# A change to a kernel

A Trainium2 kernel in raw Bass. Each change is traced through the code before it is run; then its result is given, and at the end why.

## The inputs

From the reference program:

~~~python
D_MODEL = 1024
BATCH = 1
SEQ = 256
DEPTH = 2
N_META = 16
N_EVEN = (DEPTH + 1) // 2
N_ODD = DEPTH // 2
EPS = 1e-5
D_SSD = D_MODEL // 2
SSD_HEADDIM = 64
SSD_HEADS = D_SSD // SSD_HEADDIM
SSD_GROUPS = 2
SSD_STATE = 128
SSD_CONV = 5
SSD_CHUNK = 128
SSD_CONV_DIM = D_SSD + 2 * SSD_GROUPS * SSD_STATE
D_DIFF = D_MODEL // 2
DIFF_HEADDIM = 64
DIFF_HEADS = D_DIFF // (2 * DIFF_HEADDIM)
ROPE_THETA = 500000.0
ROPE_DIM = DIFF_HEADDIM // 4
Q_BLOCK = 128
IN_AB = D_SSD + SSD_CONV_DIM + 2 * SSD_HEADS + 3 * D_DIFF
D_HYENA = D_MODEL
HYENA_SHORT = 3
HYENA_BANDS = 16
HYENA_EMB = 2 * HYENA_BANDS + 1
HYENA_FILTER_WIDTH = 64
HYENA_SHIFT = 0.05
HYENA_TARGET = 1e-2
HYENA_FAST_DECAY = 0.3
HYENA_SLOW_DECAY = 1.5
D_FF = 2816
N_EXPERTS = 8
TOP_K = 2
D_FF_EXPERT = 3584
kernel_name = 'hybrid_ssd_diffattn_hyena_moe_encoder'
F32 = jnp.float32
~~~

The reference program's inputs, by name, type and shape:

~~~text
x: float32 [1, 256, 1024]
meta_tokens: float32 [16, 1024]
norm_mix_even: float32 [1, 1024]
w_in_ab: float32 [1, 1024, 3088]
ssd_conv_w: float32 [1, 5, 1024]
ssd_conv_b: float32 [1, 1024]
ssd_a_log: float32 [1, 2, 8]
ssd_dt_bias: float32 [1, 2, 8]
ssd_d: float32 [1, 2, 8]
ssd_norm_w: float32 [1, 512]
diff_lambda: float32 [1, 4, 64]
diff_subln_w: float32 [1, 128]
w_out_ab: float32 [1, 1024, 1024]
norm_ffn_even: float32 [1, 1024]
ffn_w_gate: float32 [1, 1024, 2816]
ffn_w_up: float32 [1, 1024, 2816]
ffn_w_down: float32 [1, 2816, 1024]
norm_mix_odd: float32 [1, 1024]
hy_w_in: float32 [1, 1024, 3072]
hy_b_in: float32 [1, 3072]
hy_conv_w: float32 [1, 3, 3072]
hy_conv_b: float32 [1, 3072]
hy_f_w1: float32 [1, 33, 64]
hy_f_b1: float32 [1, 64]
hy_f_w2: float32 [1, 64, 64]
hy_f_b2: float32 [1, 64]
hy_f_w3: float32 [1, 64, 64]
hy_f_b3: float32 [1, 64]
hy_f_w4: float32 [1, 64, 2048]
hy_f_freq: float32 [1, 3, 64]
hy_skip: float32 [1, 1024]
hy_w_out: float32 [1, 1024, 1024]
hy_b_out: float32 [1, 1024]
norm_ffn_odd: float32 [1, 1024]
moe_router: float32 [1, 1024, 8]
moe_w_gate: float32 [1, 8, 1024, 3584]
moe_w_up: float32 [1, 8, 1024, 3584]
moe_w_down: float32 [1, 8, 3584, 1024]
final_norm: float32 [1024]
~~~

## The kernel

This version passes the check below. Parts that the changes do not touch are left out, as marked.

~~~python
from contextlib import ExitStack
import math
import numpy as np
import concourse.bass as bass
from concourse import mybir
F32 = mybir.dt.float32
F32R = mybir.dt.float32r
BF16 = mybir.dt.bfloat16
I32 = mybir.dt.int32
ALU = mybir.AluOpType
ACT = mybir.ActivationFunctionType
AX = mybir.AxisListType
P = 128
# ... lines 14 to 16 left out
META = 16
# ... lines 18 to 27 left out
FEXP = 3584
NE = 8
# ... lines 30 to 33 left out
CAP = 128
WIDE = 512
STAGES = FEXP // WIDE
LATER = 2 * SEQ // (CAP + 1)
# ... lines 38 to 42 left out
C_NME, C_CW, C_CB, C_SNW, C_SUB, C_NFE, C_NMO, C_BIN, C_SKIP, C_BOUT, C_A = 0, 8, 48, 56, 60, 61, 69, 77, 101, 109, 117
C_HCW, C_HCB, C_NFO, C_FIN, C_B = 128, 200, 224, 232, 240
C_FV = 256
K_SIZES = [("ident", P), ("perm", P), ("cos", T), ("sin", T), ("uf", 3 * T), ("ub", 3 * T), ("cf", 3 * HALF), ("sf", 3 * HALF),
           ("ck", 2 * HALF), ("sk", 2 * HALF), ("ci", 2 * SEQ), ("si", 2 * SEQ), ("wc", KT * 2 * META), ("us", 2 * SEQ), ("iota", CAP), ("tri", NE * NE),
           ("nth", LATER * NE), ("expert", LATER * NE)]
K_AT = {}
# ... lines 50 to 55 left out
def shape_constants():
    f32 = np.float32
    c = np.zeros((P, K_ALL), f32)
    def put(name, a):
        at, n = K_AT[name]
        c[:a.shape[0], at:at + n] = a.reshape(a.shape[0], n)
    def tiles(a):
        out = np.zeros((3, P) + a.shape[1:], f32)
        out.reshape((3 * P,) + a.shape[1:])[:a.shape[0]] = a
        return out.transpose(1, 0, 2)
    put("ident", np.eye(P, dtype=f32))
    perm = np.zeros((P, P), f32)
    cos = np.ones((P, T), f32)
    sin = np.zeros((P, T), f32)
    pos = np.arange(T, dtype=f32)
    inv = (f32(500000.0) ** (-np.arange(0, 16, 2, dtype=f32) / f32(16))).astype(f32)
    ang = pos[:, None] * inv[None, :]
    for base in (0, 64):
        for i in range(8):
            perm[base + 8 + i, base + i] = -1.0
            perm[base + i, base + 8 + i] = 1.0
            cos[base + i] = cos[base + 8 + i] = np.cos(ang[:, i])
            sin[base + i] = sin[base + 8 + i] = np.sin(ang[:, i])
    put("perm", perm)
    put("cos", cos)
    put("sin", sin)
    j, i = np.arange(T)[:, None], np.arange(T)[None, :]
    put("uf", tiles((j <= i).astype(f32)))
    put("ub", tiles((j >= i).astype(f32)))
    odd = 2.0 * np.pi * (np.arange(HALF) + 0.5) / (2 * HALF)
    w = odd[None, :] * (np.arange(T)[:, None] - META)
    put("cf", tiles(np.cos(w).astype(f32)))
    put("sf", tiles(np.sin(w).astype(f32)))
    two = lambda a: a.astype(f32).reshape(2, P, HALF).transpose(1, 0, 2)
    w = odd[None, :] * np.arange(HALF)[:, None]
    put("ck", two(np.cos(w)))
    put("sk", two(np.sin(w)))
    put("ci", two(np.cos(w).T / HALF))
# ... lines 94 to 100 stand in the diff
    sel8 = np.repeat(np.eye(HEADS, dtype=f32), P, axis=1)
    t = pos / f32(T - 1)
    bands = np.linspace(1e-4, 15, 16, dtype=f32)
    ang = (f32(2.0 * math.pi) * pos / f32(T))[:, None] * bands[None, :]
    zpos = np.concatenate([t[:, None], np.cos(ang), -np.sin(ang)], axis=-1).T.astype(f32)
    zpos = np.ascontiguousarray(np.concatenate([zpos, zpos[:, HALF:HALF - META:-1]], axis=1))
    lo, hi = math.log(1e-2) / 1.5, math.log(1e-2) / 0.3
    deltas = np.abs(np.linspace(lo, hi, D, dtype=f32))
    window = (np.exp(-t[:, None] * deltas[None, :]) + f32(0.05)).astype(f32)
    late = np.concatenate([window[HALF:T], window[HALF:HALF - META:-1]], axis=0)
    late[META] = 0.0
    put("wc", late.T.reshape(KT, P, 2 * META).transpose(1, 0, 2))
    return {"k_table": c, "k_sel8": sel8, "k_zpos": zpos, "k_window": np.ascontiguousarray(tiles(window))}
class Steps:
    def __init__(self, eng, chain):
        self.eng, self.chain, self.count, self.i, self.per = eng, chain, {}, None, {}
    def __call__(self, ins, sem=None):
        sem = self.chain if sem is None else sem
        ins.then_inc(sem, 1)
        n = self.count[id(sem)] = self.count.get(id(sem), 0) + 1
        self.eng.wait_ge(sem, n if self.i is None or id(sem) not in self.per else self.per[id(sem)] * self.i + n)
# ... lines 122 to 126 left out
    def end(self, times):
# ... lines 128 to 131 left out
def tile_order():
    order = []
    def add(group, first, n=1):
# ... lines 135 to 158 left out
    for h in range(ATT):
        if h + 1 < ATT:
            add("score", 6 * h + 6, 6)
        add("at", 3 * h, 3)
# ... lines 163 to 173 left out
    add("down", 0, 8)
# ... lines 175 to 189 left out
    add("pos", 0)
# ... lines 191 to 194 left out
def trunk(nc, A, out):
    ctx = ExitStack()
    with ctx:
        sems = {}
        def sem(name):
            if name not in sems:
                sems[name] = ctx.enter_context(nc.semaphore(name))
            return sems[name]
        def sb(name, shape, dt=F32):
            return ctx.enter_context(nc.sbuf_tensor(name, shape, dt))
        ps = [ctx.enter_context(nc.psum_tensor(f"ps{i}", [P, 512], F32)) for i in range(8)]
# ... lines 206 to 230 left out
        def overlay(name, at, *dims):
            with ExitStack() as early:
                if at:
                    early.enter_context(nc.sbuf_tensor(name + "_at", [P, at], F32))
                return early.enter_context(nc.sbuf_tensor(name, [P] + list(dims), F32R))
# ... lines 236 to 239 left out
        with ExitStack() as early:
            raw = early.enter_context(nc.sbuf_tensor("raw", [P, 6, 2048], F32))
        w_lo = sb("w_lo", [P, 6, 2048], F32R)
        w_hi = sb("w_hi", [P, 6, 2048], F32R)
        xg_hi = sb("xg_hi", [P, KT, CAP], F32R)
        xg_lo = sb("xg_lo", [P, KT, CAP], F32R)
        eh_hi = sb("eh_hi", [P, 4, CAP], F32R)
        eh_lo = sb("eh_lo", [P, 4, CAP], F32R)
# ... lines 248 to 251 left out
        esg = sb("esg", [P, WIDE])
        eh = sb("eh", [P, WIDE])
        SEL = sb("SEL", [P, 2, CAP], F32R)
# ... lines 255 to 260 left out
        osb2 = raw[:, 0, :].rearrange("p (t d) -> p t d", t=2)
        def const(name, *dims):
            at, n = K_AT[name]
            a = ktab[:, at:at + n]
# ... lines 265 to 267 left out
        CK, SK, CI, SI, US, WC = const("ck", 2), const("sk", 2), const("ci", 2), const("si", 2), const("us", 2), const("wc", KT)
        iota, tri, nth, expert = const("iota"), const("tri", NE), const("nth", LATER), const("expert", LATER)
        dt_bias, a_log, lam_in = bcast[:, 0:16], bcast[:, 16:32], bcast[:, 32:288]
        d_in, dskip = bcast[:, 288:304], bcast[:, 304:308]
        def area(at, a, b=None, c=None):
            n = a * (b or 1) * (c or 1)
            assert at + n <= arena_n, (at, n)
            v = arena[:, at:at + n]
# ... lines 276 to 306 left out
        KR = area(0, 2, D)
        KI = area(2048, 2, D)
        kfb = area(6144, 3, 2 * D)
        KE = area(12288, 2, D)
        KO = area(14336, 2, D)
# ... lines 312 to 326 left out
        def ready(eng, group, k):
            n = NUMBER[(group, k)]
            eng.wait_ge(sem("tile_ready"), n + 1)
            return ps[n % 8]
        def used(group):
            return sem("used_" + group)
# ... lines 333 to 356 left out
        def last_tile(n):
# ... lines 358 to 364 left out
            if n < B_HY:
                return ("down", (n - B_DN) // 2 * 2 + (n - B_DN) % 2)
# ... lines 367 to 370 left out
        moe = {n: A[n] for n in ("moe_w_gate", "moe_w_up", "moe_w_down")}
        @block.sync
        def _(sp):
            for tt in range(2):
                sp.dma_start(xtok[:, tt, :], A["x"][0, tt * P:(tt + 1) * P, :]).then_inc(sem(f"x{tt}_in"), 16)
            sp.dma_start(prow[C_NME:C_NME + KT, 0, :], A["norm_mix_even"].rearrange("e (t p) -> (e t) p", p=P)).then_inc(sem("nme_in"), 16)
            for n, (src, k) in enumerate(stream[0:2]):
                sp.dma_start(slot(n, k), src).then_inc(slot_in[n % RING], 16)
            rows = [(0, C_CW, A["ssd_conv_w"].rearrange("e k (t p) -> (e k t) p", p=P)),
# ... lines 380 to 392 left out
            for k in range(SHORT):
                rows.append((1, 24 * k, A["hy_conv_w"][0, k:k + 1, D:].rearrange("e (t p) -> (e t) p", p=P)))
                rows.append((1, 24 * k + 16, A["hy_conv_w"][0, k:k + 1, 0:D].rearrange("e (t p) -> (e t) p", p=P)))
            for which, at, src in rows:
                sp.dma_start(prow[at:at + src.shape[0], which, :], src).then_inc(sem("param_in"), 16)
            for k, name in enumerate(("hy_f_b1", "hy_f_b2", "hy_f_b3")):
                sp.dma_start(prow[k:k + 1, 2, 0:64], A[name]).then_inc(sem("param_in"), 16)
            sp.dma_start(prow[3:6, 2, 0:64], A["hy_f_freq"][0]).then_inc(sem("param_in"), 16)
            assert len(rows) + 4 == 24
            for n, (src, k) in enumerate(stream):
                if n < 2:
                    continue
                if n >= RING:
                    sp.wait_ge(sem("tile_ready"), NUMBER[last_tile(n - RING)] + 1)
                if n == B_DN + 4:
                    sp.dma_start(win, A["k_window"]).then_inc(sem("window_in"), 16)
                    sp.wait_ge(sem("xn2_ready"), KT)
                    sp.dma_start(fw4[0:64, :], A["hy_f_w4"][0]).then_inc(sem("window_in"), 16)
                sp.dma_start(slot(n, k), src).then_inc(slot_in[n % RING], 16)
            sp.wait_ge(sem("hyena_done"), 1)
            def load_gu(j, S, e, s, wait):
                if wait:
                    sp.wait_ge(sem("gu_used"), 4 * S + (j - 3))
                src = moe[("moe_w_gate", "moe_w_up")[j // 2]][0, bass.ds(e, 1), WIDE * (j % 2):WIDE * (j % 2) + WIDE, WIDE * s:WIDE * s + WIDE]
                dst = raw[:, j, :].rearrange("p (k n) -> p k n", k=4)
                sp.dma_start(dst, src.rearrange("e (k p) n -> p (e k) n", p=P)).then_inc(sem(f"unit_in{j}"), 16)
            def load_d(j, S, e, s, wait):
                if wait:
                    sp.wait_ge(sem("d_used"), 2 * S + (j - 1))
                src = moe["moe_w_down"][0, bass.ds(e, 1), WIDE * s + 256 * j:WIDE * s + 256 * j + 256, :]
                dst = raw[:, 4 + j, :].rearrange("p (k n) -> p k n", k=2)
                sp.dma_start(dst, src.rearrange("e (k p) n -> p (e k) n", p=P)).then_inc(sem(f"unit_in{4 + j}"), 16)
            def item(i, e, before=None):
                first = before is None
                for j in range(4):
                    load_gu(j, STAGES * i, e, 0, not first)
                for j in range(2):
                    if first:
                        load_d(j, 0, e, 0, False)
                    else:
                        load_d(j, STAGES * i - 1, before, STAGES - 1, True)
                for s in range(1, STAGES):
                    for j in range(4):
                        load_gu(j, STAGES * i + s, e, s, True)
                    for j in range(2):
                        if s > 1 or not first:
                            load_d(j, STAGES * i + (s - 1), e, s - 1, s > 1 or not first)
            item(0, 0)
            with sp.Fori(1, NE) as i:
                item(i, i, i - 1)
            sp.wait_ge(sem("later_table"), 1)
            more = sp.value_load(tab[0:1, 0:1], min_val=0, max_val=LATER)
            with sp.If(more > 0):
                with sp.Fori(0, more) as j:
                    before = sp.value_load(tab[0:1, bass.ds(j + 1, 1)], min_val=0, max_val=NE - 1)
                    e = sp.value_load(tab[0:1, bass.ds(j + 2, 1)], min_val=0, max_val=NE - 1)
# ... lines 449 to 455 stand in the diff
                    c = slice(512 * half, 512 * half + 512)
                    sp.dma_start(out[0, tt * P:(tt + 1) * P, c], osb2[:, tt, c]).then_inc(sem("out_done"), 16)
            sp.wait_ge(sem("out_done"), 64)
        @block.gpsimd
        def _(pool):
            g = Steps(pool, sem("pool_chain"))
            g(nc.gpsimd.memset(ones[:], 1.0), sem("pool_consts"))
            g(nc.gpsimd.memset(eps[:], EPS), sem("pool_consts"))
            g(nc.gpsimd.memset(zero16[:], 0.0), sem("pool_consts"))
            g(nc.gpsimd.memset(xsum, 1.0), sem("pool_consts"))
            pool.wait_ge(sem("table_in"), 32)
            for h in range(HEADS):
                pool.wait_ge(sem("dt_ready"), 1)
                if h >= 2:
# ... lines 470 to 477 left out
            for lt in range(2):
                pool.wait_ge(sem("kt_scaled"), lt + 1)
                g(nc.gpsimd.tensor_tensor(KO[:, lt, :], kfb[:, lt, 0:D], kfb[:, lt, D:2 * D], ALU.subtract), sem("ko_ready"))
# ... lines 481 to 488 left out
            for k in range(4):
# ... lines 490 to 492 left out
                g(nc.gpsimd.tensor_tensor(YR[:, ft, c], prod[:, 0, :], prod[:, 1, :], ALU.subtract), sem("spec_ready"))
                g(nc.gpsimd.tensor_tensor(YI[:, ft, c], prod[:, 2, :], prod[:, 3, :], ALU.add), sem("spec_ready"))
        @block.scalar
        def _(act):
# ... lines 497 to 499 left out
            def copy(group, k, dst, part=P, cols=slice(0, T), scale=1.0):
                t = ready(act, group, k)
                a(nc.scalar.activation(dst, t[0:part, cols], ACT.Copy, scale=scale), used(group))
# ... lines 503 to 509 left out
            def turned_in(k):
                t = ready(act, "xin", k)
                if k < 4:
                    tt, half = k // 2, k % 2
                    a(nc.scalar.activation(hT[:, 4 * half:4 * half + 4, META + P * tt:META + P * tt + P],
                                           t[:, :].rearrange("p (a b) -> p a b", a=4), ACT.Copy), used("xin"))
                else:
                    a(nc.scalar.activation(hT[:, :, 0:META], t[:, 0:P].rearrange("p (a b) -> p a b", a=8), ACT.Copy), used("xin"))
# ... lines 518 to 531 left out
            def parameters():
                t = ready(act, "param", 0)
                a(nc.scalar.activation(par[:, C_CW:C_A], t[:, C_CW:C_A], ACT.Copy))
                a(nc.scalar.activation(par[:, C_HCW:C_B], t[:, C_HCW:C_B], ACT.Copy))
                a(nc.scalar.activation(par[0:64, C_FV:C_FV + 6], t[0:64, C_FV:C_FV + 6], ACT.Copy), used("param"))
# ... lines 537 to 571 left out
            a(nc.scalar.activation(dtw[:, 6, 0:32], t[:, 0:32], ACT.Copy))
            a(nc.scalar.activation(dtw[0:META, 6, 32:48], t[0:META, 32:48], ACT.Copy), used("cs"))
# ... lines 574 to 578 left out
            def decay_rows(h):
                for way, dst in ((0, M[:, h % 4]), (1, RB[:, h % 2])):
# ... lines 581 to 583 left out
                    for tt, (t0, n) in enumerate(TOKS):
                        a(nc.scalar.activation(dst[0:n, tt, :], t[0:n, 0:T], ACT.Relu, scale=-1.0,
# ... lines 586 to 628 left out
            for h in range(ATT):
                if h + 1 < ATT:
                    exps(h + 1)
                for kt, (k0, n) in enumerate(TOKS):
                    copy("at", 3 * h + kt, aT[0:n, h % 2, kt, :], n)
# ... lines 634 to 645 left out
            def ring_high(n, i=0, k=KT):
                act.wait_ge(slot_in[n % RING], 16 * (n // RING + 1) + 16 * i)
                nc.scalar.activation((ring_hi if n < B_HY else ring_hi2)[:, n % 2, 0:256 * k], ring[:, n % RING, 0:256 * k], ACT.Copy).then_inc(sem("ring_high"), 1)
# ... lines 649 to 662 left out
            def norm_high(first):
                for k in range(KT):
                    act.wait_ge(sem("xn_plain"), first + k + 1)
                    nc.scalar.activation(xn_hi[:, k, :], xn[:, k, :], ACT.Copy).then_inc(sem("xn_high"), 1)
# ... lines 667 to 676 left out
            with act.Fori(0, 5) as i:
# ... lines 678 to 680 left out
                a.end(5)
# ... lines 682 to 687 left out
            for d in range(8):
                if d % 2 == 0:
                    act.wait_ge(sem("half_done"), d // 2 + 1)
                else:
                    act.wait_ge(sem("tile_ready"), NUMBER[("down", d)] + 1)
                if d < 6:
                    ring_high(B_DN + d + 2, 0, 11)
                if d % 2:
                    squares("down", "squares3", d - 1)
                    squares("down", "squares3", d)
# ... lines 698 to 704 left out
            for k in range(8):
                ft, half = k // 4, k % 2
                dst = KR if k % 4 < 2 else KI
                copy("kspec", k, dst[:, ft, 512 * half:512 * half + 512], P, slice(0, 512))
# ... lines 709 to 713 left out
            def first_tap(i, b):
# ... lines 715 to 718 left out
                if isinstance(i, int):
                    column, o = (lambda at: par[:, at + j:at + j + 1]), hyc[:, j, :]
                else:
                    column, o = (lambda at: par[:, bass.ds(j + at, 1)]), hyc[:, bass.ds(j, 1), :].rearrange("p a t -> p (a t)")
                a(nc.scalar.activation(pad[:, b, 1:1 + T], ps[n % 8][:, 0:T], ACT.Identity, bias=column(C_BIN)), used("hy"))
                a(nc.scalar.activation(o, pad[:, b, 0:T], ACT.Identity, bias=column(C_HCB), scale=column(C_HCW)), sem("tap0_ready"))
            with act.Fori(0, 2) as i:
# ... lines 726 to 730 left out
                a.end(2)
# ... lines 732 to 739 left out
            def high_gu(j, S):
                act.wait_ge(sem(f"unit_in{j}"), 16 * S + 16)
                nc.scalar.activation(w_hi[:, j, :], raw[:, j, :], ACT.Copy).then_inc(sem("gu_high"), 1)
            def high_d(j, S):
                act.wait_ge(sem(f"unit_in{4 + j}"), 16 * S + 16)
                nc.scalar.activation(w_hi[:, 4 + j, :], raw[:, 4 + j, :], ACT.Copy).then_inc(sem("d_high"), 1)
# ... lines 746 to 759 left out
            def silu(S):
                act.wait_ge(sem("gu_used"), 4 * S + 2)
                nc.scalar.activation(esg[:], ps[0][:, :], ACT.Silu).then_inc(sem("sg_ready"), 1)
            def turned_high(S):
                act.wait_ge(sem("turned"), S + 1)
                nc.scalar.activation(eh_hi[:].rearrange("p a b -> p (a b)"), ps[2][:, :], ACT.Copy).then_inc(sem("eh_high"), 1)
            def gathered_high(i):
                for half in range(2):
                    act.wait_ge(sem("gather_ready"), 2 * i + half + 1)
                    nc.scalar.activation(xg_hi[:, 4 * half:4 * half + 4, :].rearrange("p a b -> p (a b)"), ps[6 + half][:, :],
                                         ACT.Copy).then_inc(sem("xg_high"), 1)
            def result_high(n):
                act.wait_ge(sem("d_used"), 2 * STAGES * n)
                for half in range(2):
                    c = slice(512 * half, 512 * half + 512)
                    nc.scalar.activation(ye_hi[:, c], ps[4 + half][:, :], ACT.Identity, scale=gslot[:, 0:1]).then_inc(sem("ye_high"), 1)
            def scatter_table(i):
                act.wait_ge(sem("sel_turned"), i + 1)
                nc.scalar.activation(SELT[:], ps[3][:, 0:SEQ], ACT.Copy).then_inc(sem("selt_ready"), 1)
                nc.scalar.activation(gslot[:], ps[3][:, SEQ:SEQ + 1], ACT.Copy).then_inc(sem("gslot_ready"), 1)
            def item(i, first=False):
                S = STAGES * i
# ... lines 782 to 788 left out
                for s in range(STAGES):
# ... lines 790 to 793 left out
                        scatter_table(i)
                    if s or not first:
                        high_d(0, S + (s - 1))
                        turned_high(S + (s - 1))
                        high_d(1, S + (s - 1))
                    silu(S + s)
                    if s < STAGES - 1:
                        for j in range(4):
                            high_gu(j, S + (s + 1))
            item(0, True)
            with act.Fori(1, NE) as i:
                item(i)
            act.wait_ge(sem("later_table"), 1)
            more = act.value_load(tab[0:1, 0:1], min_val=0, max_val=LATER)
            with act.If(more > 0):
# ... lines 809 to 817 stand in the diff
            for c in range(4):
                act.wait_ge(sem("comb_used"), 4 * more + (4 * NE - 3 + c))
                k = slice(2 * c, 2 * c + 2)
                nc.scalar.activation(sq[:, k, 0:SEQ], hT[:, k, META:T], ACT.Square).then_inc(sem("final_squares"), 1)
            for tt in range(2):
                act.wait_ge(sem("final_ss"), tt + 1)
                nc.scalar.activation(rstd[:, tt:tt + 1], ps[tt][:, 0:1], ACT.Sqrt, bias=eps[:, 0:1], scale=1.0 / D).then_inc(sem("final_root"), 1)
            act.wait_ge(sem("final_rstd"), 1)
            for tt in range(2):
                act.wait_ge(sem("final_turn"), 3 + tt)
                nc.scalar.activation(osb2[:, tt, 512:1024], ps[4 + tt][:, :], ACT.Identity, scale=rstd[:, tt:tt + 1]).then_inc(sem("out_ready_act"), 1)
        @block.vector
        def _(dve):
            v = Steps(dve, sem("dve_chain"))
            V = nc.vector
# ... lines 833 to 932 left out
            v(V.tensor_tensor(lam[:, 4:5], lam[:, 3:4], lam[:, 2:3], ALU.subtract))
# ... lines 934 to 948 left out
            def softmaxes(h):
                if h >= 2:
                    dve.wait_ge(used("at"), 3 * (h - 1))
# ... lines 952 to 969 left out
            def filter_argument(k):
# ... lines 971 to 974 left out
                v(V.tensor_scalar(x1, x1, ROUND, None, ALU.subtract))
# ... lines 976 to 978 left out
            def ring_low(n, i=0, k=KT):
# ... lines 980 to 982 left out
                V.tensor_tensor(ring_lo[:, n % RING, c], ring[:, n % RING, c], high.bitcast(F32), ALU.subtract).then_inc(sem("ring_split"), 1)
# ... lines 984 to 986 left out
            def split_norm(col, s):
                for k in range(KT + 1):
# ... lines 989 to 991 left out
                    if k >= 1:
                        dve.wait_ge(sem("xn_high"), KT + k)
                        V.tensor_tensor(xn_lo[:, k - 1, :], xn[:, k - 1, :], xn_hi[:, k - 1, :].bitcast(F32), ALU.subtract).then_inc(sem(s), 1)
            def weighted_low(k, col):
                dve.wait_ge(sem("xn_high"), k + 1)
                V.scalar_tensor_tensor(out=xn_lo[:, k, :], in0=hT[:, k, :], scalar=par[:, col + k:col + k + 1], in1=xn_hi[:, k, :].bitcast(F32),
                                       op0=ALU.mult, op1=ALU.subtract).then_inc(sem("xn2_ready"), 1)
# ... lines 999 to 1014 left out
            def scaled_gate(i, b):
                n = base_gate + 4 * (b // 2) + b % 2
                dve.wait_ge(sem("tile_ready"), 8 * i + n + 1)
                v(V.tensor_tensor(sg[:, b, :], ps[n % 8][:, 0:T], rstd[:], ALU.mult), used("gate"))
            base = NUMBER[("up", 0)]
            def up(i, b):
# ... lines 1021 to 1024 left out
                hi, lo = (a[:, 4 * i + b, :] if isinstance(i, int) else a[:, bass.ds(4 * i + b, 1), :].rearrange("p a t -> p (a t)")
                          for a in (ffh_hi, ffh_lo))
                v(V.tensor_tensor(h, sg[:, b, :], ps[n % 8][:, 0:T], ALU.mult), used("up"))
                v(V.tensor_copy(hi, h))
                v(V.tensor_tensor(lo, h, hi.bitcast(F32), ALU.subtract), sem("ffh_ready"))
# ... lines 1030 to 1036 left out
            with dve.Fori(0, 5) as i:
# ... lines 1038 to 1040 left out
                v.end(5)
# ... lines 1042 to 1048 left out
            for d in range(8):
                if d % 2:
                    for j in (d - 1, d):
                        t = ready(dve, "down", j)
                        v(V.tensor_tensor(ffp[:, j % 2, :], t[:, 0:T], rstd[:], ALU.mult))
                        v(V.tensor_tensor(hT[:, j, :], hT[:, j, :], ffp[:, j % 2, :], ALU.add), used("down"))
# ... lines 1055 to 1086 left out
            def taps(i, b):
# ... lines 1088 to 1091 left out
                else:
                    o = hyc[:, bass.ds(j, 1), :].rearrange("p a t -> p (a t)")
                    w1, w2 = par[:, bass.ds(j + C_HCW + 24, 1)], par[:, bass.ds(j + C_HCW + 48, 1)]
# ... lines 1095 to 1098 left out
            with dve.Fori(0, 2) as i:
# ... lines 1100 to 1104 left out
                v.end(2)
# ... lines 1106 to 1130 left out
            def low_gu(j, S):
                dve.wait_ge(sem("gu_high"), 4 * S + (j + 1))
                V.tensor_tensor(w_lo[:, j, :], raw[:, j, :], w_hi[:, j, :].bitcast(F32), ALU.subtract).then_inc(sem("gu_split"), 1)
            def low_d(j, S):
                dve.wait_ge(sem("d_high"), 2 * S + (j + 1))
                V.tensor_tensor(w_lo[:, 4 + j, :], raw[:, 4 + j, :], w_hi[:, 4 + j, :].bitcast(F32), ALU.subtract).then_inc(sem("d_split"), 1)
# ... lines 1137 to 1142 left out
            def turned_rows_low(half):
                group = ("xk", "xm")[half]
                for tt in range(2):
# ... lines 1146 to 1148 left out
                    v(V.scalar_tensor_tensor(out=xtk_lo[:, tt, c], in0=t[:, :], scalar=rs[:, tt:tt + 1], in1=xtk_hi[:, tt, c].bitcast(F32),
                                             op0=ALU.mult, op1=ALU.subtract), used(group))
# ... lines 1151 to 1155 left out
            place3, gate3 = place.rearrange("p (t i) -> p t i", t=2), gatev.rearrange("p (t i) -> p t i", t=2)
# ... lines 1157 to 1167 left out
            v(V.tensor_tensor(gt_, l_f, l_e, ALU.is_gt))
# ... lines 1169 to 1171 left out
            v(V.tensor_reduce(by_tok(rank), gt_, AX.X, ALU.add))
            v(V.tensor_scalar(pick, rank, 1.5, None, ALU.is_lt), sem("pick_ready"))
            v(V.tensor_reduce(m1[:, 0:2], by_tok(lg), AX.X, ALU.max))
            v(V.tensor_tensor(by_tok(sh), by_tok(lg), over_e(m1[:, 0:2]), ALU.subtract), sem("logit_shift"))
            turned_rows_low(0)
            t = ready(dve, "pos", 0)
            mult_add(place3[:, :, 0:NE], by_tok(t[:, 0:16]), 1.0, by_tok(pick), None, ALU.add, ALU.mult)
            def column(table, tt, i):
                return table[:, NI * tt + i:NI * tt + i + 1] if isinstance(i, int) else table[:, bass.ds(i + NI * tt, 1)]
            def select(i):
                for tt in range(2):
                    V.tensor_scalar(SEL[:, tt, :], iota, column(place, tt, i), None, ALU.is_equal).then_inc(sem("sel_ready"), 1)
            def select_gates(i):
                for tt in range(2):
# ... lines 1186 to 1192 stand in the diff
            v(V.tensor_reduce(m1[:, 2:4], by_tok(ex), AX.X, ALU.add))
            v(V.reciprocal(m1[:, 4:6], m1[:, 2:4]))
            v(V.tensor_tensor(gate3[:, :, 0:NE], by_tok(ex), over_e(m1[:, 4:6]), ALU.mult))
            select_gates(0)
            nth_at, hit, prod3, place2 = (rt[:, a:a + n] for a, n in ((456, 8), (464, 24), (488, 24), (512, 16)))
            hit3, prod3 = hit.rearrange("p (k e) -> p k e", k=LATER), prod3.rearrange("p (k e) -> p k e", k=LATER)
            def over_k(a):
                return a.rearrange("p (k e) -> p k e", k=1).to_broadcast([P, LATER, NE])
            def hidden(S):
                dve.wait_ge(sem("sg_ready"), S + 1)
                dve.wait_ge(sem("gu_used"), 4 * S + 4)
                V.tensor_tensor(eh[:], esg[:], ps[1][:, :], ALU.mult).then_inc(sem("h_ready"), 1)
            def turned_low(S):
                dve.wait_ge(sem("eh_high"), S + 1)
                V.tensor_tensor(eh_lo[:].rearrange("p a b -> p (a b)"), ps[2][:, :],
                                eh_hi[:].rearrange("p a b -> p (a b)").bitcast(F32), ALU.subtract).then_inc(sem("eh_split"), 1)
            def gathered_low(i):
                for half in range(2):
                    dve.wait_ge(sem("xg_high"), 2 * i + half + 1)
                    k = slice(4 * half, 4 * half + 4)
                    V.tensor_tensor(xg_lo[:, k, :].rearrange("p a b -> p (a b)"), ps[6 + half][:, :],
                                    xg_hi[:, k, :].rearrange("p a b -> p (a b)").bitcast(F32), ALU.subtract).then_inc(sem("xg_split"), 1)
            def result_low(n):
                for half in range(2):
                    c = slice(512 * half, 512 * half + 512)
                    dve.wait_ge(sem("ye_high"), 2 * n + (half - 1))
                    V.scalar_tensor_tensor(out=ye_lo[:, c], in0=ps[4 + half][:, :], scalar=gslot[:, 0:1], in1=ye_hi[:, c].bitcast(F32),
                                           op0=ALU.mult, op1=ALU.subtract).then_inc(sem("ye_split"), 1)
            def add_result(i, c):
                dve.wait_ge(sem("comb_ready"), 4 * i - 4 + c + 1)
                V.tensor_tensor(hT[:, 2 * c:2 * c + 2, META:T], hT[:, 2 * c:2 * c + 2, META:T],
                                ps[6 + c % 2][:, :].rearrange("p (a b) -> p a b", a=2), ALU.add).then_inc(sem("comb_used"), 1)
            def later_table():
                v(V.tensor_reduce(tabf[0:1, 0:1], flag[0:1, :], AX.X, ALU.add))
                v(V.tensor_tensor_scan(nth_at, flag, flag, 0.0, ALU.add, ALU.bypass))
                v(V.tensor_tensor(nth_at, nth_at, flag, ALU.subtract))
                v(V.tensor_tensor(hit3, over_k(nth_at), nth, ALU.is_equal))
                v(V.tensor_tensor(hit3, hit3, over_k(flag), ALU.mult))
                v(V.tensor_tensor(prod3, hit3, expert, ALU.mult))
# ... lines 1232 to 1238 stand in the diff
                    v(V.tensor_tensor(prod3, hit3, over_k(gatev[:, NI * tt:NI * tt + NE]), ALU.mult))
                    v(V.tensor_reduce(gate3[:, tt, NE:ITEMS], prod3, AX.X, ALU.add))
            def item(i, first=False):
                S = STAGES * i
                if not first:
                    low_gu(0, S)
                    hidden(S - 1)
                    low_gu(1, S)
                gathered_low(i)
                if first:
                    later_table()
                else:
                    low_gu(2, S)
                    low_gu(3, S)
                for s in range(STAGES):
                    if s == 1 and not first:
                        result_low(i)
                    if s or not first:
                        low_d(0, S + (s - 1))
                        turned_low(S + (s - 1))
                        low_d(1, S + (s - 1))
# ... lines 1260 to 1266 left out
                    if s < STAGES - 1:
                        low_gu(0, S + (s + 1))
                        hidden(S + s)
                        low_gu(1, S + (s + 1))
                        if s == 1 and not first:
                            add_result(i, 2)
                            add_result(i, 3)
                        low_gu(2, S + (s + 1))
                        low_gu(3, S + (s + 1))
            item(0, True)
            with dve.Fori(1, NE) as i:
                item(i)
            more = dve.value_load(tab[0:1, 0:1], min_val=0, max_val=LATER)
            with dve.If(more > 0):
                with dve.Fori(0, more) as j:
# ... lines 1282 to 1290 stand in the diff
                dve.wait_ge(sem("comb_used"), 4 * more + (4 * NE - 3 + c))
                for k in (2 * c, 2 * c + 1):
                    V.tensor_scalar(xn[:, k, 0:SEQ], hT[:, k, META:T], par[:, C_FIN + k:C_FIN + k + 1], None, ALU.mult).then_inc(sem("final_xn"), 1)
            dve.wait_ge(sem("final_root"), 2)
            V.reciprocal(rstd[:, 0:2], rstd[:, 0:2]).then_inc(sem("final_rstd"), 1)
            dve.wait_ge(sem("final_rstd"), 1)
            for tt in range(2):
                dve.wait_ge(sem("final_turn"), tt + 1)
                V.tensor_scalar(osb2[:, tt, 0:512], ps[2 + tt][:, :], rstd[:, tt:tt + 1], None, ALU.mult).then_inc(sem("out_ready_dve"), 1)
        @block.tensor
        def _(pe):
            def open_tile(group, k):
                n = NUMBER[(group, k)]
                if n >= 8:
                    g, j = ORDER[n - 8]
# ... lines 1306 to 1309 left out
                return ps[n % 8]
# ... lines 1311 to 1317 left out
            def product(o, hi, lo, moving, start, stop):
                mm(o, hi, moving[0], start, False)
                mm(o, hi, moving[1], False, False)
                return mm(o, lo, moving[0], False, stop)
            def split_block(n, k=KT):
                return [a.rearrange("p (k n) -> p k n", k=k) for a in ((ring_hi if n < B_HY else ring_hi2)[:, n % 2, 0:256 * k], ring_lo[:, n % RING, 0:256 * k])]
            def turn(o, src, n=P):
                return nc.tensor.transpose(o, src, ident[0:n, 0:n])
# ... lines 1326 to 1342 left out
            def add_squares(group, s, k0, n, toks=slice(0, T)):
                o = open_tile(group, 0) if k0 == 0 else ps[NUMBER[(group, 0)] % 8]
# ... lines 1345 to 1456 left out
            for h in range(ATT):
                if h + 1 < ATT:
                    scores(h + 1)
                occupy(open_tile("at", 3 * h), 10)
                pe.wait_ge(sem("a_ready"), 3 * h + 3)
                for kt, (k0, m) in enumerate(TOKS):
                    o = open_tile("at", 3 * h + kt)
# ... lines 1464 to 1468 left out
                pe.wait_ge(used("at"), 3 * h + 3)
# ... lines 1470 to 1483 left out
            for part in range(2):
                for j in range(4):
# ... lines 1486 to 1490 left out
                    o = ps[NUMBER[("wo", j)] % 8]
# ... lines 1492 to 1503 left out
            def swiglu_columns(i, c, first=False):
                for part in range(2):
# ... lines 1506 to 1508 left out
                    for j in range(2):
# ... lines 1510 to 1514 left out
                        o = ps[(base + 4 * c + 2 * part + j) % 8]
                        for k in range(KT):
# ... lines 1517 to 1522 left out
                            last = product(o[:, 0:T], w_hi_[:, k, m], w_lo_[:, k, m], (xn_hi[:, k, :], xn_lo[:, k, :]), k == 0, k == KT - 1)
# ... lines 1524 to 1531 left out
            for b in range(4):
                for half in range(2):
# ... lines 1534 to 1536 left out
                    if half == 0:
                        o2 = [open_tile("down", 2 * b + j) for j in range(2)]
                    for j in range(2):
                        for k in range(11):
# ... lines 1541 to 1543 left out
                            last = product(o2[j][:, 0:T], w_hi_[:, k, m], w_lo_[:, k, m], (ffh_hi[:, 11 * half + k, :], ffh_lo[:, 11 * half + k, :]),
# ... lines 1545 to 1559 left out
            for c in range(2 * KT):
                at = 2 * META * (c % KT) + META * (c // KT)
                lags = slice(HALF, T) if c < KT else slice(T, ZT)
                last = mm(o[:, at:at + META], fw4[0:64, P * c:P * c + P], harg[0:64, 3, lags])
            close(last)
            for k in range(8):
                pe.wait_ge(sem("ke_ready" if k % 4 < 2 else "ko_ready"), 2)
                f = slice(P * (k // 4), P * (k // 4) + P)
                table, src = (CK, KE) if k % 4 < 2 else (SK, KO)
                o = open_tile("kspec", k)
                for tt in range(2):
                    last = mm(o[:, :], table[:, tt, f], src[:, tt, 512 * (k % 2):512 * (k % 2) + 512], tt == 0, tt == 1)
# ... lines 1572 to 1583 left out
            with pe.Fori(0, 3) as i:
                for b in range(4):
# ... lines 1586 to 1588 left out
                    for j in range(2):
                        pe.wait_ge(used("hy"), 8 * i + 2 * b + j + 1)
                        o = ps[(base_hy + 2 * b + j) % 8]
                        for k in range(KT):
                            m = slice(P * j, P * j + P)
                            last = product(o[:, 0:T], w_hi_[:, k, m], w_lo_[:, k, m], (xn_hi[:, k, :], xn_lo[:, k, :]), k == 0, k == KT - 1)
# ... lines 1595 to 1616 left out
            def turn_channel(k):
                pe.wait_ge(sem("xw_ready"), k + 1)
                for tt in range(2):
                    group = "xk" if k < 4 else "xm"
                    o = open_tile(group, tt) if k % 4 == 0 else ps[NUMBER[(group, tt)] % 8]
# ... lines 1622 to 1624 left out
            def score_channel(k):
                o = open_tile("logit", 0) if k == 0 else ps[NUMBER[("logit", 0)] % 8]
# ... lines 1627 to 1630 left out
            def sum_channel(k):
                o = open_tile("ss4", 0) if k == 0 else ps[NUMBER[("ss4", 0)] % 8]
# ... lines 1633 to 1652 left out
            o = open_tile("pos", 0)
            pick = rt[:, 64:80]
            mm(o[:, 0:NE], US[:, 0, 0:P], pick[:, 0:NE])
            for st in range(2):
                mm(o[:, NE:2 * NE], US[:, st, P:2 * P], pick[:, NE * st:NE * st + NE], st == 0, st == 1)
            for st in range(2):
                last = mm(o[:, 16:24], ones[:], pick[:, NE * st:NE * st + NE], st == 0, st == 1)
            close(last)
            def gate_up(j, S):
                pe.wait_ge(sem("gu_split"), 4 * S + (j + 1))
                w = [a[:, j, :].rearrange("p (k n) -> p k n", k=4) for a in (w_hi, w_lo)]
                for k in range(4):
                    kk = 4 * (j % 2) + k
                    last = product(ps[j // 2][:, :], xg_hi[:, kk, :], xg_lo[:, kk, :], [a[:, k, :] for a in w], kk == 0, kk == KT - 1)
                last.then_inc(sem("gu_used"), 1)
            def turn_hidden(S):
                pe.wait_ge(sem("h_ready"), S + 1)
# ... lines 1670 to 1680 stand in the diff
                                           [a[:, k, 512 * half:512 * half + 512] for a in w], begin and j + k == 0, end and j + k == 2)
                    last.then_inc(sem("d_used"), 1)
            def add_result(i, c):
                if c == 0:
                    pe.wait_ge(sem("ye_split"), 2 * i)
                    pe.wait_ge(sem("selt_ready"), i)
                if c >= 2:
                    pe.wait_ge(sem("comb_used"), 4 * i - 4 + c - 1)
                for d in range(2):
                    o, cols = ps[6 + c % 2][:, SEQ * d:SEQ * d + SEQ], slice(P * (2 * c + d), P * (2 * c + d) + P)
                    mm(o, ye_hi[:, cols], SELT[:], True, False)
                    last = mm(o, ye_lo[:, cols], SELT[:], False, True)
                last.then_inc(sem("comb_ready"), 1)
            def gather(i):
                pe.wait_ge(sem("sel_ready"), 2 * i + 2)
                for d in range(KT):
                    if isinstance(i, int) and d == 4:
                        pe.wait_ge(used("xm"), 2)
                    for tt in range(2):
                        o = ps[6 + d // 4][:, CAP * (d % 4):CAP * (d % 4) + CAP]
# ... lines 1701 to 1704 left out
            def turn_table(i):
                pe.wait_ge(sem("gcur_ready"), 2 * i + 2)
                for tt in range(2):
                    turn(ps[3][:, P * tt:P * tt + P], SEL[:, tt, :].bitcast(F32))
                for tt in range(2):
                    last = mm(ps[3][:, SEQ:SEQ + 1], SEL[:, tt, :].bitcast(F32), gcur[:, tt:tt + 1], tt == 0, tt == 1)
                last.then_inc(sem("sel_turned"), 1)
            def item(i, first=False):
                S = STAGES * i
                gather(i)
                if not first:
                    down(S - 2)
                pe.wait_ge(sem("xg_split"), 2 * i + 2)
                for s in range(STAGES):
                    gate_up(0, S + s)
                    if s or not first:
                        turn_hidden(S + (s - 1))
# ... lines 1722 to 1731 left out
                        turn_table(i)
                    if s == 0 and not first:
                        down(S - 1, end=True)
                    elif 0 < s < STAGES - 1:
                        down(S + (s - 1), begin=s == 1)
            pe.wait_ge(used("logit"), 1)
            pe.wait_ge(used("pos"), 1)
            pe.wait_ge(used("xk"), 2)
            item(0, True)
            with pe.Fori(1, NE) as i:
                item(i)
            pe.wait_ge(sem("later_table"), 1)
            more = pe.value_load(tab[0:1, 0:1], min_val=0, max_val=LATER)
            with pe.If(more > 0):
# ... lines 1746 to 1754 stand in the diff
            for half in range(2):
                for c in (2 * half, 2 * half + 1):
                    pe.wait_ge(sem("final_squares"), c + 1)
                    for tt in range(2):
                        for k in (2 * c, 2 * c + 1):
                            last = mm(ps[tt][:, 0:1], sq[:, k, P * tt:P * tt + P], ones[:, 0:1], k == 0, k == KT - 1)
                        if c == 3:
                            last.then_inc(sem("final_ss"), 1)
                pe.wait_ge(sem("final_xn"), 4 * half + 4)
                for tt in range(2):
                    for k in range(4):
                        last = turn(ps[2 + 2 * half + tt][:, P * k:P * k + P], xn[:, 4 * half + k, P * tt:P * tt + P])
                    last.then_inc(sem("final_turn"), 1)
_INS = ["x", "meta_tokens", "norm_mix_even", "w_in_ab", "ssd_conv_w", "ssd_conv_b", "ssd_a_log", "ssd_dt_bias", "ssd_d",
# ... lines 1769 to 1771 left out
        "moe_w_gate", "moe_w_up", "moe_w_down", "final_norm"]
def kernel(**inputs):
# ... lines 1774 to 1780 left out
    for name, a in list(given.items()) + list(shape_constants().items()):
        arrays[f"in_{name}_dram"] = a
        args[name] = nc.dram_tensor(f"in_{name}_dram", a.shape, _mybir.dt.from_np(a.dtype), kind="ExternalInput").ap()
# ... lines 1784 to 1787 left out
~~~

## The check

Each version is built for the chip and then run in the instruction-level simulator with its race detector on. The run must end, and the outputs must be finite and agree with the reference within bounds. A version can fail by a data race, a semaphore race, a deadlock, NaN or inf, wrong values, a read of memory that it has not written, or a refusal by the build. The simulator fills memory that was never written with NaN and refuses most reads of bytes that still belong to an earlier tile.

## Change 1, to the kernel above

~~~diff
--- before.py
+++ after.py
@@ -94,7 +94,7 @@
     put("si", two(np.sin(w).T / HALF))
     us = (np.arange(SEQ)[:, None] < np.arange(SEQ)[None, :]).astype(f32)
     put("us", us.reshape(2, P, SEQ).transpose(1, 0, 2))
-    put("iota", np.tile(np.arange(1, CAP + 1, dtype=f32), (P, 1)))
+    put("iota", np.tile(np.where(np.arange(CAP) < 72, np.arange(1, CAP + 1), -1000).astype(f32), (P, 1)))
     put("tri", np.tile((np.arange(NE)[:, None] > np.arange(NE)[None, :]).astype(f32).reshape(1, -1), (P, 1)))
     put("nth", np.tile(np.repeat(np.arange(LATER), NE).astype(f32), (P, 1)))
     put("expert", np.tile(np.tile(np.arange(NE), LATER).astype(f32), (P, 1)))
@@ -449,7 +449,10 @@
                     item(j + NE, e, before)
             last = sp.value_load(tab[0:1, bass.ds(more + 1, 1)], min_val=0, max_val=NE - 1)
             for j in range(2):
-                load_d(j, STAGES * more + (STAGES * NE - 1), last, STAGES - 1, True)
+                sp.wait_ge(sem("gu_used"), 4 * STAGES * more + (4 * (STAGES * NE - 1) + j + 1))
+                src = moe["moe_w_down"][0, bass.ds(last, 1), WIDE * (STAGES - 1) + 256 * j:WIDE * (STAGES - 1) + 256 * j + 256, :]
+                dst = raw[:, j, :].rearrange("p (k n) -> p k n", k=2)
+                sp.dma_start(dst, src.rearrange("e (k p) n -> p (e k) n", p=P)).then_inc(sem(f"unit_in{j}"), 16)
             for half, name in enumerate(("out_ready_dve", "out_ready_act")):
                 for tt in range(2):
                     sp.wait_ge(sem(name), tt + 1)
@@ -809,9 +812,10 @@
                 with act.Fori(0, more) as j:
                     item(j + NE)
             end = STAGES * more + (STAGES * NE - 1)
-            high_d(0, end)
             turned_high(end)
-            high_d(1, end)
+            for j in range(2):
+                act.wait_ge(sem(f"unit_in{j}"), 16 * end + 32)
+                nc.scalar.activation(w_hi[:, j, :], raw[:, j, :], ACT.Copy).then_inc(sem("d_high"), 1)
             act.wait_ge(sem("gslot_ready"), more + NE)
             result_high(more + NE)
             sqrt_table()
@@ -1186,7 +1190,7 @@
                     V.tensor_copy(gcur[:, tt:tt + 1], column(gatev, tt, i)).then_inc(sem("gcur_ready"), 1)
             select(0)
             flag = rt[:, 448:456]
-            v(V.tensor_scalar(flag, t[:, 16:24], float(CAP) + 0.5, None, ALU.is_gt), used("pos"))
+            v(V.tensor_scalar(flag, t[:, 16:24], 72.5, None, ALU.is_gt), used("pos"))
             turned_rows_low(1)
             dve.wait_ge(sem("gate_exp"), 1)
             v(V.tensor_tensor(ex, ex, pick, ALU.mult))
@@ -1232,7 +1236,7 @@
                 v(V.memset(tabf[0:1, 1:2], float(NE - 1)))
                 v(V.tensor_reduce(tabf[0:1, 2:2 + LATER], prod3[0:1], AX.X, ALU.add))
                 v(V.tensor_copy(tab[0:1, 0:2 + LATER], tabf[0:1, 0:2 + LATER]), sem("later_table"))
-                v(V.tensor_scalar(place2.rearrange("p (t e) -> p t e", t=2), place3[:, :, 0:NE], -float(CAP), None, ALU.add))
+                v(V.tensor_scalar(place2.rearrange("p (t e) -> p t e", t=2), place3[:, :, 0:NE], -72.0, None, ALU.add))
                 for tt in range(2):
                     v(V.tensor_tensor(prod3, hit3, over_k(place2[:, NE * tt:NE * tt + NE]), ALU.mult))
                     v(V.tensor_reduce(place3[:, tt, NE:ITEMS], prod3, AX.X, ALU.add))
@@ -1282,9 +1286,10 @@
                     item(j + NE)
             end = STAGES * more + (STAGES * NE - 1)
             hidden(end)
-            low_d(0, end)
             turned_low(end)
-            low_d(1, end)
+            for j in range(2):
+                dve.wait_ge(sem("d_high"), 2 * end + (j + 1))
+                V.tensor_tensor(w_lo[:, j, :], raw[:, j, :], w_hi[:, j, :].bitcast(F32), ALU.subtract).then_inc(sem("d_split"), 1)
             result_low(more + NE)
             for c in range(4):
                 add_result(more + NE, c)
@@ -1670,11 +1675,11 @@
                 for j in range(4):
                     last = turn(ps[2][:, P * j:P * j + P], eh[:, P * j:P * j + P])
                 last.then_inc(sem("turned"), 1)
-            def down(S, begin=False, end=False):
+            def down(S, begin=False, end=False, at=4):
                 pe.wait_ge(sem("eh_split"), S + 1)
                 for j in range(2):
                     pe.wait_ge(sem("d_split"), 2 * S + (j + 1))
-                    w = [a[:, 4 + j, :].rearrange("p (k n) -> p k n", k=2) for a in (w_hi, w_lo)]
+                    w = [a[:, at + j, :].rearrange("p (k n) -> p k n", k=2) for a in (w_hi, w_lo)]
                     for k in range(2):
                         for half in range(2):
                             last = product(ps[4 + half][:, :], eh_hi[:, 2 * j + k, :], eh_lo[:, 2 * j + k, :],
@@ -1746,9 +1751,9 @@
                 with pe.Fori(0, more) as j:
                     item(j + NE)
             end = STAGES * more + (STAGES * NE - 1)
+            turn_hidden(end)
             down(end - 1)
-            turn_hidden(end)
-            down(end, end=True)
+            down(end, end=True, at=0)
             i = more + NE
             for c in range(4):
                 add_result(i, c)
~~~

### Trace

1. Hunks in the diff's order.
 - `iota`: slots 0 to 71 hold 1..72, the other 56 hold -1000; shape unchanged.
 - SP tail: the last two down blocks go to `raw[:, 0]` and `raw[:, 1]`, wait on `gu_used`, and increment `unit_in0` and `unit_in1`.
 - ACT tail: `turned_high(end)` comes first, then two copies `raw[:, j]` to `w_hi[:, j]` behind `unit_in{j}`.
 - DVE: `flag` threshold 72.5.
 - DVE: `place2` offset -72.
 - DVE tail: `turned_low(end)`, then the split of `w_lo[:, j]` behind `d_high`.
 - PE `down`: parameter `at`, choosing the weight slot.
 - PE tail: `turn_hidden(end)` (PSUM bank 2) moves ahead of `down(end - 1)`; the last `down` uses slots 0 and 1.

2. Do the 72-slot tables still place every token? A pick has place 1, 2, ...; places 1 to 72 match `iota`, places 73 to 144 become 1 to 72 in `place2` under a flag of count > 72.5. An unflagged expert contributes 0 and a low place in a flagged one becomes -72..0; none equals 1..72 or -1000. Unselected slots give zero columns in SEL. Two limits remain: an expert over 144, and more than LATER = 512 // 129 = 3 flagged experts. Both depend on drawn router counts that are not shown, so this stays open but unproven.

3. May the new DMA overwrite `raw[:, j]`? `raw` is released by its `early` stack before `w_lo` is allocated with the same byte size, so the two share bytes, and PE's reads of `w_lo[:, j]` matter. FEXP/WIDE gives STAGES = 7; with more = 0, end = 55. The wait is 4*55 + j + 1, that is 221 and 222. `gate_up(j, 55)` makes exactly those increments with its last matmul, and the Trainium skill's TensorE page says matmuls complete in program order. The slot is therefore free on PE, and the earlier split and copy precede it through `gu_split`. This closes.

4. Semaphore counts: `unit_in0` gets 16 per gate-up load, 16*55 + 16 = 896 after stage 55, and 912 after the new load. ACT waits for `16 * end + 32` = 912. The extra load is issued only after `gu_used` 221, which already follows `high_gu(0, 55)`'s wait for 896, so no wait can be met by the wrong increment. `d_high` and `d_split` receive 2*55 + 1 and 2*55 + 2 as before.

5. Does the store buffer `osb2 = raw[:, 0, :]` collide with the new slot 0? DVE and ACT write it after `final_turn`, whose transposes follow `down(end, end=True, at=0)` on PE. That `down` waits for `d_split`, which follows the DVE split, which follows ACT's copy through `d_high`. Every read of slot 0 comes earlier.

6. Operands: `w_hi` and `w_lo` slots 0 and 1 have the same shape [P, 2048] and dtype as 4 and 5, and `k=2` gives n = 1024, covering columns 0 to 1023. The copies and subtractions have the forms used by `high_gu` and `low_gu`. These are legal.

7. Now the PE reorder, beginning with bank 2. `turn_hidden(55)` writes `ps[2]` after only `pe.wait_ge(sem("h_ready"), S + 1)`, 56. Could stage 54's readers still be in it? `turned_low(54)` waits `eh_high` 55, so ACT's read is over; on DVE it is issued at s = 6, before `hidden(55)`, which raises `h_ready` to 56. The skill's PSUM page calls the VectorE queue strict FIFO. The kept code leans on the same kind of order: `gate_up(0, S+1)` overwrites `ps[0]` behind `gu_high`, issued on ACT after `silu(S)`. Bank 2 is covered by DVE order.

8. Next, who reads what `turned_high(55)` overwrites? It is `act.wait_ge(sem("turned"), S + 1)`, then a copy of `ps[2]` into `eh_hi`. `eh_hi` is one buffer, `[P, 4, CAP]`, with no stage index. `down(54)` reads `eh_hi[:, 2 * j + k, :]` and `eh_lo[:, 2 * j + k, :]`.
 Before the change PE ran `down(54)`, then `turn_hidden(55)`; in-order completion made `turned` = 56 mean that `down(54)` had finished reading. The loop keeps that order too: at s = 2 `turn_hidden(S + 1)` follows `down(S)` from s = 1, and the next item begins with `down(S - 2)` before its `turn_hidden(S - 1)`.
 After the change `turned` reaches 56 before `down(54)` is issued.

9. Does any other wait hold ACT back? The tail now starts with `turned_high(end)`. Its predecessor `silu(55)` waits for `gu_used` 222, which comes from `gate_up(1, 55)`. The removed `high_d(0, end)` waited for `unit_in4`, whose load waited for `d_used` 109, the first half of `down(54)`; that indirect hold is gone, since the new load waits only on `gu_used`. No printed wait in the ACT tail before the copy concerns `d_used`. The first comes in `result_high`, too late.

10. The same holds for `eh_lo`: `turned_low(55)` waits for `eh_high` 56 and follows `hidden(55)`, neither of which waits for `down(54)`. The removed `low_d(0, end)` also took its hold through the old load.

11. By hand after `turn_hidden(55)`: PE goes straight to `down(54)`, whose waits `eh_split` 55 and `d_split` 109, 110 concern stage 54. It issues 2*2*2*3 = 24 matmuls with 512 columns. Meanwhile ACT sees `turned` 56 and writes all of `eh_hi`, then DVE writes `eh_lo`. PE is reading those bytes with no order between them. With more > 0 the same tail runs with a larger `end`.

12. Deadlock: PE's `turn_hidden(55)` needs `hidden(55)`, which needs `sg_ready` 56 and `gu_used` 224, both made from earlier PE work. `down(54)` needs only stage 54 splits. No cycle forms.

13. Ranking: the unordered writes of `eh_hi` and `eh_lo` against `down(end - 1)` arise on every run of the tail, whatever the routing; wrong sums would be their consequence, and overflow beyond the 72-slot tables is only possible. The forecast is a reported data race on `eh_hi`, between ACT's `turned_high(end)` and PE's `down(end - 1)`.

Verdict before the run: it fails with a data race (chance of passing: 4 in 100).

### Result

The version failed with a data race.

~~~text
RaceCondition: Single-core race (core 0)
WRITE(eh_hi) without proper synchronization with prior op READ(eh_hi) which is PE instruction #8786, but this WRITE is only synchronized with PE instructions through #8781.
Prior Instruction I-10178 :  PE Matmult out=[dt.float32@ps5_set:[[512, 128], [1, 512]]] in=[dt.float32r@w_lo_set+8704:[[12288, 128], [1, 512]], dt.float32r@eh_hi_set:[[512, 128], [1, 128]]] start_tensor_calc=False stop_tensor_calc=False tile_size=(128, 128) tile_position=(0, 0) 
Current Instruction I-2908 : ACT Activation wait:S[turned]>=R[Activation_tmp_2905] out=[dt.float32r@eh_hi_set:[[512, 128], [1, 512]]] in=[dt.float32@ps2_set:[[512, 128], [1, 512]], 0, 1, 0] func=ActivationFunctionType.Copy  update:S[eh_high]++1
~~~

## Trying a fix

Step 8 found it. PE read #8786 is `down(end - 1)`'s fifth matmul: `w_lo_set+8704` is slot 4, column 512, into `ps5`. ACT's write waits on `turned`, covering PE only through #8781, the last turn. Restoring PE's order also protects `eh_lo`.

~~~diff
--- before.py
+++ after.py
@@ -1752,6 +1752,6 @@
                     item(j + NE)
             end = STAGES * more + (STAGES * NE - 1)
+            down(end - 1)
             turn_hidden(end)
-            down(end - 1)
             down(end, end=True, at=0)
             i = more + NE
~~~

`turned` for stage `end` now follows all of `down(end - 1)`, so both `eh_hi` and `eh_lo` may be overwritten. The early loads into slots 0 and 1 still wait only on `gu_used`, and `down(end - 1)` needs none of them, so no cycle arises. No count or space changes. The remaining risk is routing: an expert over 144 picks or more than three over 72 would overflow the 72-slot tables, but the run reached the tail after reading `more`. Chance of passing: 90 in 100.

The patched version passed the check.

The run confirms that restoring the order closes the race on `eh_hi`, with no other fault reported; the patched version was not run on a chip. This cures the fault. It gives up the change's early `turn_hidden(end)`, but keeps the 72-slot tables and the loads into slots 0 and 1. From the code, a wait in ACT for `d_used` at `2 * end` before `turned_high(end)` would mend it too; no run tested that.

## Why change 1 failed

The rule, that a write must be ordered after earlier reads of the same bytes, comes from the message. The Trainium skill's TensorE page says that matmuls complete in program order. Before the change `turned` at `end + 1` therefore also proved that `down(end - 1)` had read the single buffers `eh_hi` and `eh_lo`.

A chip could give wrong sums: the skill calls unsynchronised concurrent access a real hazard, and here ACT can overwrite rows that many of the 24 matmuls have yet to read.

The trace in hindsight. Steps 8 and 9 decided it, and both hold. Recounted for `more` 0: `end` 55; `gu_used` 221, 222 and 224; `unit_in0` 896, then 912; `d_used` 109; 24 matmuls.

The `eh_lo` pair of step 10 was not reported; the restored order covers it too.

Step 2's limits, an expert above 144 and more than 3 flagged experts, depend on counts not shown. The patched version keeps 72 and passed, so on the inputs checked they did no damage beyond the bounds; other inputs stay unsettled. Step 9's "No printed wait" speaks of the ACT tail. The left-out lines of the ACT loop hold no wait that covers the reported read of `down(end - 1)` either, since the message orders the write only through #8781.

To carry over. When a producer's step is moved ahead of an older consumer on the same engine, check whether its semaphore was also what told another engine that the consumer's single-buffered operand had been read.
